# A change to a kernel

A Trainium2 kernel in raw Bass. Each change is traced through the code before it is run; then its result is given, and at the end why.

## The inputs

From the reference program:

~~~python
D_MODEL = 1024
BATCH = 1
SEQ = 256
DEPTH = 2
D_MIX = D_MODEL
ML_WIDTH = D_MIX // 2
ML_HEADS = 4
ML_HEAD_DIM = ML_WIDTH // ML_HEADS
RG_WIDTH = D_MIX - ML_WIDTH
RG_BLOCKS = 8
RG_BLOCK_DIM = RG_WIDTH // RG_BLOCKS
RG_C = 8.0
CONV_WIDTH = 4
CHUNK = 128
D_IN = 4 * ML_WIDTH + 2 * ML_HEADS + 2 * RG_WIDTH
D_FF_DENSE = ((8 * D_MODEL // 3 + 127) // 128) * 128
N_EXPERTS = 8
TOP_K = 2
D_FF_EXPERT = 7 * D_MODEL // 2
N_DENSE = (DEPTH + 1) // 2
N_MOE = DEPTH // 2
EPS = 1e-6
kernel_name = 'hybrid_mlstm_rglru_moe'
_drawn_inputs = setup_inputs
def setup_inputs(seed: int = 0) -> dict:
    key = jax.random.key(seed)
    ks = jax.random.split(key, 32)
    def nrm(k, shape, scale):
        return scale * jax.random.normal(k, shape, jnp.float32)
    def gain(k, shape):
        return 1.0 + 0.02 * jax.random.normal(k, shape, jnp.float32)
    f_bias = jnp.linspace(3.0, 6.0, ML_HEADS, dtype=jnp.float32)
    ml_b_if = jnp.concatenate([nrm(ks[3], (DEPTH, ML_HEADS), 0.1),
                               f_bias + nrm(ks[4], (DEPTH, ML_HEADS), 0.1)], axis=-1)
    u = jax.random.uniform(ks[10], (DEPTH, RG_WIDTH), jnp.float32, 0.9, 0.999)
    a0 = u ** (1.0 / RG_C)
    rg_lam = jnp.log(a0) - jnp.log1p(-a0)
    return {
        'x': nrm(ks[0], (BATCH, SEQ, D_MODEL), 1.0),
        'norm_mix_g': gain(ks[1], (DEPTH, D_MODEL)),
        'w_in': nrm(ks[2], (DEPTH, D_MODEL, D_IN), D_MODEL ** -0.5),
        'ml_b_if': ml_b_if,
        'ml_norm_g': gain(ks[5], (DEPTH, ML_WIDTH)),
        'rg_conv_w': nrm(ks[6], (DEPTH, CONV_WIDTH, RG_WIDTH), CONV_WIDTH ** -0.5),
        'rg_conv_b': nrm(ks[7], (DEPTH, RG_WIDTH), 0.01),
        'rg_w_a': nrm(ks[8], (DEPTH, RG_BLOCKS, RG_BLOCK_DIM, RG_BLOCK_DIM), RG_BLOCK_DIM ** -0.5),
        'rg_b_a': nrm(ks[9], (DEPTH, RG_WIDTH), 0.01),
        'rg_w_x': nrm(ks[11], (DEPTH, RG_BLOCKS, RG_BLOCK_DIM, RG_BLOCK_DIM), RG_BLOCK_DIM ** -0.5),
        'rg_b_x': nrm(ks[12], (DEPTH, RG_WIDTH), 0.01),
        'rg_lam': rg_lam,
        'rg_norm_g': gain(ks[13], (DEPTH, RG_WIDTH)),
        'w_out': nrm(ks[14], (DEPTH, D_MIX, D_MODEL), D_MIX ** -0.5),
        'norm_ffn_g': gain(ks[15], (DEPTH, D_MODEL)),
        'ffn_w_gate': nrm(ks[16], (N_DENSE, D_MODEL, D_FF_DENSE), D_MODEL ** -0.5),
        'ffn_w_up': nrm(ks[17], (N_DENSE, D_MODEL, D_FF_DENSE), D_MODEL ** -0.5),
        'ffn_w_down': nrm(ks[18], (N_DENSE, D_FF_DENSE, D_MODEL), D_FF_DENSE ** -0.5),
        'moe_w_router': nrm(ks[19], (N_MOE, D_MODEL, N_EXPERTS), D_MODEL ** -0.5),
        'moe_w_gate': nrm(ks[20], (N_MOE, N_EXPERTS, D_MODEL, D_FF_EXPERT), D_MODEL ** -0.5),
        'moe_w_up': nrm(ks[21], (N_MOE, N_EXPERTS, D_MODEL, D_FF_EXPERT), D_MODEL ** -0.5),
        'moe_w_down': nrm(ks[22], (N_MOE, N_EXPERTS, D_FF_EXPERT, D_MODEL), D_FF_EXPERT ** -0.5),
        'norm_final_g': gain(ks[23], (D_MODEL,)),
    }
def setup_inputs(seed=0):
    import zlib
    import numpy as np
    out = dict(_drawn_inputs(seed))
    spreads = {}
    factors = {'ml_norm_g': 2.922, 'rg_b_a': 21.59, 'rg_b_x': 10.694, 'norm_final_g': 8.479}
    for name, (base, spread) in spreads.items():
        noise = np.random.default_rng([zlib.crc32(name.encode()), seed]).standard_normal(out[name].shape)
        drawn = base * np.exp(spread * noise) if base else spread * noise
        out[name] = jnp.asarray(drawn.astype(out[name].dtype))
    for name, factor in factors.items():
        out[name] = (out[name] * factor).astype(out[name].dtype)
    return out
~~~

## The kernel

This version passes the check below. Parts that the changes do not touch are left out, as marked.

~~~python
from contextlib import ExitStack
import numpy as np
import concourse.bass as bass
from concourse import mybir
F32 = mybir.dt.float32
F32R = mybir.dt.float32r
I32 = mybir.dt.int32
U32 = mybir.dt.uint32
ALU = mybir.AluOpType
ACT = mybir.ActivationFunctionType
AX = mybir.AxisListType
P = 128
BANK = 512
RAW = 6
SPLIT = 3
UNIT = 2048
# ... lines 17 to 26 left out
def hybrid_kernel(nc, x, norm_mix_g, w_in, ml_b_if, ml_norm_g, rg_conv_w, rg_conv_b, rg_w_a, rg_b_a,
                  rg_w_x, rg_b_x, rg_lam, rg_norm_g, w_out, norm_ffn_g, ffn_w_gate, ffn_w_up,
                  ffn_w_down, moe_w_router, moe_w_gate, moe_w_up, moe_w_down, norm_final_g, out):
    _, S, D = x.shape
    LAYERS = w_in.shape[0]
    ML = ml_norm_g.shape[1]
    RG = rg_lam.shape[1]
# ... lines 34 to 39 left out
    TT = S // P
    KD = D // P
    KR = RG // P
    GB = rg_w_a.shape[2]
    CONV_PAD = TAPS - 1
    assert (LAYERS, TT, KD, KR, H, DH, E) == (2, 2, 8, 4, 4, P, 8)
    COLS = UNIT // KD
    MIX_UNITS = (4 * ML + 2 * RG) // COLS
    OUT_UNITS = D * D // (P * UNIT)
    FFN_STEPS = FD // COLS
    MIX0 = 0
    FFN0 = MIX0 + MIX_UNITS + OUT_UNITS
    MIX1 = FFN0 + 3 * FFN_STEPS
    MOE0 = MIX1 + MIX_UNITS + OUT_UNITS
    FB = FE // BANK
    ITEM_UNITS = 6 * FB
    OVER = E
    assert MIX_UNITS == 12 and OUT_UNITS == 4 and FFN_STEPS % 2 == 1 and ITEM_UNITS % RAW == 0
    with ExitStack() as ctx:
        def sb(name, shape, dt=F32):
            return ctx.enter_context(nc.sbuf_tensor(name, shape, dt))
# ... lines 61 to 76 stand in the diff
        small_lo = sb("small_lo", [P, SMALL + P], F32R)
        small_raw = sb("small_raw", [P, SMALL + P])
        smallT = sb("smallT", [E, S])
        ident = sb("ident", [P, P])
        tri = sb("tri", [P, P])
        ones = sb("ones", [P, P])
        last = sb("last", [P, P])
        acausal = sb("acausal", [P, P])
        iota = sb("iota", [P, P])
        block_a = sb("block_a", [P, KR, P])
        block_x = sb("block_x", [P, KR, P])
        gain_row = sb("gain_row", [P, D])
        if_bias = sb("if_bias", [P, LAYERS, 2 * H])
        arena = [sb(f"arena{i}", [P, 1024]) for i in range(10)]
        x_pad = sb("x_pad", [P, KR, S + CONV_PAD])
        PROWS = LAYERS * (2 * KD + (TAPS + 5) * KR)
        pcol = sb("pcol", [P, PROWS])
        sml = sb("sml", [P, 512])
        qT, kT, v_tok, sig_o, w_dec, decT, num_s, kwc, r_g, i_g = arena
        c4 = lambda t: t[:, :].rearrange("p (c h s) -> p c h s", c=TT, h=H)
        hv = lambda t: t.rearrange("p (h s) -> p h s", h=H)
        rv = lambda t: t[:, :].rearrange("p (k s) -> p k s", k=KR)
        hv4 = lambda bank: bank.rearrange("p (h s) -> p h s", h=H)
        num_s_half = lambda c: num_s[:, c * BANK:(c + 1) * BANK]
        kw_tok = kwc[:, 0:BANK].rearrange("p (h s) -> p h s", h=H)
        c_st = kwc[:, BANK:2 * BANK].rearrange("p (h s) -> p h s", h=H)
        xc = xn[:, 0, :].rearrange("p (k s) -> p k s", k=KR)
        gate_g = xn[:, 1, :].rearrange("p (k s) -> p k s", k=KR)
        silu_s = qT[:, :].rearrange("p (b n) -> p b n", b=2)
        hid = kT[:, :].rearrange("p (b n) -> p b n", b=2)
# ... lines 107 to 113 left out
        ssq, std, rstd = cols(TT), cols(TT), cols(TT)
# ... lines 115 to 155 left out
        ps = ctx.enter_context(nc.psum_tensor("ps", [P, 8, BANK], F32))
        SM = 2
        loaded = [sem(f"unit_loaded{i}") for i in range(RAW)]
        hi_done, lo_done = sem("unit_hi_done"), sem("unit_lo_done")
        used = sem("unit_used")
# ... lines 161 to 166 left out
        resid_ready, std_ready, xn_ready = sem("resid_ready"), sem("std_ready"), sem("xn_ready")
        xT_ps, u_hi_s, u_lo_s = sem("xT_in_psum"), sem("u_hi_s"), sem("u_lo_s")
        proj_out = sem("projection_evacuated")
        small_ps, smallT_s = sem("small_ps"), sem("smallT_s")
        acc_half = sem("acc_first_tile")
# ... lines 172 to 182 left out
        a_s, a2_s, sqrt_in, sqrt_out = sem("decay_s"), sem("decay_sq_s"), sem("sqrt_in"), sem("sqrt_out")
        ix_s, y_s = sem("gated_input_s"), sem("y_rg_raw_s")
# ... lines 185 to 198 left out
        def mix_cols(l, j):
            starts = [4 * ML + 2 * H, 0, ML, 2 * ML, 4 * ML + 2 * H + RG, 3 * ML]
            if j < MIX_UNITS:
                c = starts[j // 2] + COLS * (j % 2)
# ... lines 203 to 208 stand in the diff
                for w, t in ((rg_w_a, block_a), (rg_w_x, block_x)):
                    eng.dma_start(t[GB * h:GB * h + GB, :, GB * h:GB * h + GB],
# ... lines 211 to 213 left out
        def _(sp):
            def load(n, src, k, extra=0):
                if n >= RAW:
                    sp.wait_ge(lo_done, extra + (n - RAW + 1))
                sp.dma_start(unit3(raw[n % RAW], k), src).then_inc(loaded[n % RAW], 16)
            def mixer(l, base, first=0):
                for j in range(first, MIX_UNITS + OUT_UNITS):
                    load(base + j, mix_cols(l, j), KD if j < MIX_UNITS else 2)
            sp.dma_start(resid[:, :, :], x_v).then_inc(x_loaded, 16)
            mixer(0, MIX0)
            gate_v, up_v, down_v = deep(ffn_w_gate[0]), deep(ffn_w_up[0]), deep(ffn_w_down[0])
            load(FFN0, gate_v[:, :, 0:COLS], KD)
            load(FFN0 + 1, up_v[:, :, 0:COLS], KD)
            with sp.Fori(0, FFN_STEPS // 2) as it:
                for a in range(2):
                    n, i = FFN0 + 2 + 3 * a, it * 2 + (1 + a)
                    load(n, gate_v[:, :, bass.ds(i * COLS, COLS)], KD, it * 6)
                    load(n + 1, up_v[:, :, bass.ds(i * COLS, COLS)], KD, it * 6)
                    load(n + 2, down_v[:, bass.ds(it * 4 + 2 * a, 2), :], 2, it * 6)
            load(MIX1 - 1, down_v[:, 2 * FFN_STEPS - 2:2 * FFN_STEPS, :], 2)
            sp.wait_ge(gx_ps, 1)
            load_blocks(sp, 1)
            mixer(1, MIX1)
            sp.wait_ge(yml_s, LAYERS)
            sp.dma_start(gain_row[:, :], norm_final_g.partition_broadcast(P)).then_inc(final_loaded, 16)
            half = KD // 2
# ... lines 240 to 268 left out
            for t in range(TT):
                sp.dma_start(out_v[:, t, :], xn[:, t, :]).then_inc(out_s, 16)
            sp.wait_ge(out_s, 16 * TT)
        @block.gpsimd
        def _(pool):
# ... lines 274 to 292 left out
            for l in range(LAYERS):
                pool.wait_ge(conv_s, l + 1)
                pool.wait_ge(gx_read, l + 1)
                g.tensor_tensor(rv(i_g), rv(i_g), xc, ALU.mult).then_inc(ix_s, 1)
                pool.wait_ge(a_s, l + 1)
                g.tensor_tensor(kT[:, :], r_g[:, :], r_g[:, :], ALU.mult).then_inc(a2_s, 1)
                pool.wait_ge(y_s, l + 1)
                g.tensor_tensor(r_g[:, :], i_g[:, :], i_g[:, :], ALU.mult).then_inc(ysq_s, 1)
        @block.scalar
        def _(act):
# ... lines 303 to 311 stand in the diff
                        if t == 0:
                            act.wait_ge(x_loaded, 16)
                            act.wait_ge(consts_s, 1)
                    else:
                        act.wait_ge(resid_ready, 2 * m - 1 + t)
                    std_tile(t)
            def std_tile(t):
                act_own.after(act, a.activation(xn[:, t, :], resid[:, t, :], ACT.Square, accum_out=ssq[:, t:t + 1]))
                a.activation(std[:, t:t + 1], ssq[:, t:t + 1], ACT.Sqrt, bias=eps_c, scale=1.0 / D).then_inc(std_ready, 1)
            def norm_hi(m, l, which):
                act.wait_ge(pcol_s, 1)
                for b in range(4):
                    act.wait_ge(xT_ps, 4 * m + b + 1)
                    for k in (2 * b, 2 * b + 1):
                        ins = a.activation(u_hi[:, k, :], ps[:, 4 + b, (k % 2) * S:(k % 2) * S + S], ACT.Copy,
                                           scale=pc(l, which, k))
                    ins.then_inc(u_hi_s, 1)
            def mixer(l, base):
                if l == 0:
                    norm_std(0)
                    hi(base)
                    act.wait_ge(small_loaded, 16 * (3 + 2 * LAYERS))
                    act.wait_ge(small_zero, 1)
# ... lines 335 to 346 stand in the diff
                    tiles = bank.rearrange("p (k s) -> p k s", k=2)
                    by_tok = lambda t: t[:, :].rearrange("p (c n) -> p c n", c=TT)[:, :, second * COLS:(second + 1) * COLS]
                    if part == 0:
                        ins = a.copy(x_pad[:, 2 * second:2 * second + 2, CONV_PAD:], tiles)
                    elif part in (1, 2):
                        ins = a.copy((qT, kT)[part - 1][:, second * BANK:(second + 1) * BANK], bank)
                    elif part == 3:
                        ins = a.copy(by_tok(v_tok), tiles)
# ... lines 355 to 359 left out
                def recurrent_gate(out_t, bias):
                    for k in range(KR):
# ... lines 362 to 394 stand in the diff
                for c in range(TT):
                    act.wait_ge(dt_ps, 2 * l + c + 1)
                    ins = a.copy(decT[:, c * BANK:(c + 1) * BANK], ps[:, 4 + c, :])
                ins.then_inc(decT_s, 1)
                act.wait_ge(c_ps, l + 1)
                a.copy(c_st, ps[:, 3, :].rearrange("p (h s) -> p h s", h=H))
# ... lines 401 to 421 stand in the diff
            at = 0
# ... lines 423 to 426 left out
            sm = lambda i: small_raw[:, i * KD * E:(i + 1) * KD * E].rearrange("p (k n) -> p k n", k=KD)
# ... lines 428 to 435 left out
            mixer(0, MIX0)
            hi(FFN0)
            hi(FFN0 + 1)
            norm_std(1)
            norm_hi(1, 0, "ffn")
            def ffn_step(n, par, i, extra, turns, has_down):
                if has_down:
                    hi(n + 2, extra, turns)
                act.wait_ge(used, extra + n + 1)
# ... lines 445 to 448 left out
                hi(nxt, extra, turns)
                act.wait_ge(hid_s, i + 1)
                if has_down:
                    act.wait_ge(used, extra + n)
                a.copy(hid_hi[:, par, :], hid[:, par, :]).then_inc(hT_hi, 1)
# ... lines 454 to 475 left out
            with act.Fori(0, n_over + E) as j:
                ju, jt = j * ITEM_UNITS, j * (ITEM_UNITS // RAW)
                def silu(n, k, extra=0):
                    act.wait_ge(used, ju + extra + (n + 1))
                    act.wait_ge(mhid, j * FB + k)
                    a.activation(silu_s[:, 0, :], ps[:, 0, :], ACT.Silu).then_inc(msilu, 1)
                def hT(k):
                    act.wait_ge(mhT_ps, j * FB + k + 1)
                    a.copy(hid_hi[:, 0, :], ps[:, 2, :]).then_inc(mhT_hi, 1)
# ... lines 485 to 497 left out
                a.copy(slotT[:, :, :], ps[:, 7, 0:TT * P].rearrange("p (t s) -> p t s", t=TT)).then_inc(sT_s, 1)
# ... lines 499 to 514 left out
                for b in range(2):
                    act.wait_ge(used, ju + (MOE0 + ITEM_UNITS))
                    a.copy(y_hi[:, b * BANK:(b + 1) * BANK], ps[:, 3 + b, :]).then_inc(yh_s, 1)
# ... lines 518 to 521 left out
        def _(dve):
            v = nc.vector
            own = lambda ins: dve_own.after(dve, ins)
# ... lines 525 to 537 stand in the diff
                        ins = v.scalar_tensor_tensor(u_lo[:, k, :], ps[:, 4 + b, (k % 2) * S:(k % 2) * S + S],
                                                     pc(l, which, k), u_hi[:, k, :].bitcast(F32), ALU.mult, ALU.subtract)
                    ins.then_inc(u_lo_s, 1)
            def log1p(z, s_, s2, p):
                own(v.tensor_scalar(s_, z, 2.0, None, ALU.add))
                own(v.reciprocal(s_, s_))
# ... lines 544 to 546 left out
                for n in (13, 11, 9, 7, 5, 3):
                    own(v.scalar_tensor_tensor(p, p, 1.0 / n, s2, ALU.add, ALU.mult))
                own(v.scalar_tensor_tensor(p, p, 1.0, s_, ALU.add, ALU.mult))
# ... lines 550 to 555 stand in the diff
                    ins = v.tensor_tensor(r, ps[:, bank + 2 * t + h, :], r, ALU.add)
                ins.then_inc(resid_ready, 1)
# ... lines 558 to 574 stand in the diff
                                    bc(if_bias[:, l, :], 1, [P, TT, 2 * H]), ALU.add))
                ig, fg = z_if[:, :, 0:H], z_if[:, :, H:2 * H]
                c2 = lambda t: t.rearrange("p (c h) -> p c h", c=TT)
                v.scalar_tensor_tensor(c2(nabs), fg, -1.0, fg, ALU.mult, ALU.min).then_inc(nabs_s, 1)
                v.scalar_tensor_tensor(lam_n, pcs(l, "lam"), -1.0, pcs(l, "lam"), ALU.mult, ALU.min).then_inc(lamn_s, 1)
                dve.wait_ge(ef_s, l + 1)
# ... lines 581 to 594 stand in the diff
                v.tensor_tensor(decT[:, :].rearrange("p (n s) -> p n s", s=P), bc(ident[:, :], 1, [P, TT * H, P]),
                                bc(r_in, 2, [P, TT * H, P]), ALU.mult).then_inc(diag_s, 1)
                dve.wait_ge(proj_out, l * MIX_UNITS + 2)
                for j in range(TAPS):
                    for k in range(KR):
                        row = x_pad[:, k, j:j + S]
                        tap = pc(l, "conv", j * KR + k)
                        if j == 0:
                            ins = v.tensor_scalar(xc[:, k, :], row, tap, pc(l, "conv_b", k), ALU.mult, ALU.add)
                        else:
                            ins = v.scalar_tensor_tensor(xc[:, k, :], row, tap, xc[:, k, :], ALU.mult, ALU.add)
# ... lines 606 to 612 stand in the diff
                own(ins)
                own(v.tensor_reduce(cmax, w_dec[:, :].rearrange("p (n s) -> p n s", s=P), AX.X, ALU.max))
# ... lines 615 to 621 stand in the diff
                own(v.tensor_tensor(m_run[:, H:2 * H], cmax[:, H:2 * H], m_prev, ALU.max))
                v.tensor_tensor(exp_in[:, 0:H], r_in[:, 0:H], sel_out[:, 0:H], ALU.subtract)
                v.tensor_tensor(exp_in[:, H:2 * H], m_prev, m_run[:, H:2 * H], ALU.subtract)
                v.scalar_tensor_tensor(exp_in[:, 2 * H:4 * H], b_cum, -1.0, m_run, ALU.mult,
# ... lines 626 to 632 stand in the diff
                    w = w_dec[:, c * BANK:(c + 1) * BANK]
                    ins = v.scalar_tensor_tensor(w, ps[:, 6 + c, :], float(DH) ** -0.5, w, ALU.mult, ALU.mult)
                ins.then_inc(dec_s, 1)
                dve.wait_ge(kt_ps, l + 1)
# ... lines 637 to 649 stand in the diff
                own(v.tensor_tensor(hv(num_s_half(1)), hv4(ps[:, 4, :]), bc(isc, 2, [P, H, P]), ALU.mult))
                v.tensor_tensor(num_s_half(1), ps[:, 7, :], num_s_half(1), ALU.add)
                own(v.tensor_tensor(den[:, H:2 * H], den[:, H:2 * H], qn, ALU.add))
                own(v.scalar_tensor_tensor(den, den, -1.0, den, ALU.mult, ALU.max))
                own(v.tensor_tensor(den, den, exp_out[:, 2 * H:4 * H], ALU.max))
                own(v.reciprocal(den, den))
                v.tensor_tensor(hv(num_s_half(0)), hv4(ps[:, 6, :]), bc(den[:, 0:H], 2, [P, H, P]), ALU.mult)
# ... lines 657 to 688 stand in the diff
                                    u_hi[:, 2 * b:2 * b + 2, :].bitcast(F32), ALU.subtract).then_inc(yT_lo, 1)
                lo(base + 16)
                dve.wait_ge(used, base + 14)
                for t in range(TT):
                    for h in range(2):
                        r = resid[:, t, h * BANK:(h + 1) * BANK]
# ... lines 695 to 710 stand in the diff
                dve.wait_ge(used, extra + (n + 2))
# ... lines 712 to 714 left out
                lo(nxt, extra)
                dve.wait_ge(hT_hi, i + 1)
                v.tensor_tensor(hid_lo[:, par, :], hid[:, par, :], hid_hi[:, par, :].bitcast(F32),
                                ALU.subtract).then_inc(hT_lo, 1)
                lo(nxt + 1, extra)
            ffn_step(FFN0, 0, 0, 0, False)
# ... lines 721 to 733 stand in the diff
            def slots(q):
# ... lines 735 to 752 left out
            v.tensor_tensor(chosen, hot1, hot2, ALU.add).then_inc(chosen_s, 1)
# ... lines 754 to 756 left out
            own(v.tensor_scalar(slot_of[:, :, 0:E], topf, -1.0, None, ALU.add))
            slots(slice(0, 1))
            v.tensor_scalar(slot_of[:, :, E:2 * E], topf, -1.0 - P, None, ALU.add)
            v.memset(tabf, 0.0)
            own(v.tensor_scalar(ov, ps[:, SM, 32:32 + E], float(P), None, ALU.is_gt))
            own(v.tensor_tensor_scan(ovc, ov, zero8, 0.0, ALU.add, ALU.add))
# ... lines 763 to 792 left out
            def scatter_add(j, q):
                for n, b in enumerate(SCATTER):
# ... lines 795 to 797 left out
                    v.scalar_tensor_tensor(r, ps[:, b, :], gate2[:, t, q], r, ALU.mult, ALU.add).then_inc(sc_add, 1)
            gather_lo(0)
            with dve.Fori(0, n_over + E) as j:
# ... lines 801 to 803 left out
                def mult(n, k, extra=0):
                    dve.wait_ge(used, ju + extra + (n + 1))
                    dve.wait_ge(msilu, j * FB + (k + 1))
                    v.tensor_tensor(hid[:, 0, :], silu_s[:, 0, :], ps[:, 1, :], ALU.mult).then_inc(mhid, 1)
                def hT(k):
                    dve.wait_ge(mhT_hi, j * FB + (k + 1))
                    v.tensor_tensor(hid_lo[:, 0, :], ps[:, 2, :], hid_hi[:, 0, :].bitcast(F32), ALU.subtract).then_inc(mhT_lo, 1)
# ... lines 811 to 841 left out
                for b in range(2):
                    dve.wait_ge(yh_s, j * 2 + (b + 1))
                    v.tensor_tensor(y_lo[:, b * BANK:(b + 1) * BANK], ps[:, 3 + b, :],
                                    y_hi[:, b * BANK:(b + 1) * BANK].bitcast(F32), ALU.subtract).then_inc(yl_s, 1)
# ... lines 846 to 848 left out
            for t in range(TT):
                dve.wait_ge(std_ready, 9 + t)
                own(v.reciprocal(rstd[:, t:t + 1], std[:, t:t + 1]))
                v.scalar_tensor_tensor(xn[:, t, :], resid[:, t, :], rstd[:, t:t + 1], gain_row[:, :],
                                       ALU.mult, ALU.mult).then_inc(fin_s, 1)
        @block.tensor
        def _(pe):
# ... lines 856 to 862 left out
                return ins
# ... lines 864 to 870 stand in the diff
            def norm_T(m):
                for t in range(TT):
                    pe.wait_ge(xn_ready, 2 * m + t + 1)
                    for k in range(KD):
                        c = (k % 2) * S + t * P
# ... lines 876 to 883 stand in the diff
                ins.then_inc(small_ps, 1)
            def small_back(i, signal):
                pe.wait_ge(smallT_s, i)
# ... lines 887 to 897 stand in the diff
            def by_token(n, bank):
                ready(n)
                w = split(n, KD)
                for t in range(TT):
                    for k in range(KD):
                        ins = triple(ps[:, bank, t * COLS:(t + 1) * COLS], lambda a: u_[a][:, k, t * P:(t + 1) * P],
                                     lambda a: w(a)[:, k, :], k == 0, k == KD - 1)
                ins.then_inc(used, 1)
            def rows_product(n, x_of, bank, first, final, tiles=TT, half=False):
                w = split(n, 2)
                for t in range(tiles):
                    for r in range(2):
                        for h in range(2):
                            ins = triple(ps[:, bank + 2 * t + h, :], lambda a: x_of(a, r, t),
                                         lambda a: w(a)[:, r, h * BANK:(h + 1) * BANK],
                                         first and r == 0, final and r == 1)
                    if half and t == 0:
                        ins.then_inc(acc_half, 1)
# ... lines 916 to 925 stand in the diff
                    (by_token if j // 2 in (3, 5) else by_column)(base + j, j % 2)
# ... lines 927 to 934 left out
                for c in range(TT):
                    ins = T.matmul(ps[:, 4 + c, :], ones[:, :], decT[:, c * BANK:(c + 1) * BANK], start=True, stop=True)
# ... lines 937 to 941 left out
                pe.wait_ge(proj_out, l * MIX_UNITS + 6)
                head = lambda t, h, c: t[:, h * S + c * P:h * S + (c + 1) * P]
                col = lambda b, h: ps[:, b, h * P:(h + 1) * P]
                for c in range(TT):
                    for h in range(H):
                        ins = T.matmul(col(6 + c, h), head(qT, h, c), head(kT, h, c), start=True, stop=True)
                ins.then_inc(qk_ps, 1)
                for h in range(H):
                    ins = T.transpose(col(3, h), head(kT, h, 0), ident[:, :])
# ... lines 951 to 955 left out
                for k in range(KR):
# ... lines 957 to 971 left out
                pe.wait_ge(proj_out, l * MIX_UNITS + 8)
# ... lines 973 to 994 left out
                for t in range(TT):
                    for k in range(KR):
                        ins = T.matmul(ps[:, SM, 48 + t:49 + t], rv(r_g)[:, k, t * P:(t + 1) * P], ones[:, 0:1],
                                       start=k == 0, stop=k == KR - 1)
# ... lines 999 to 1001 left out
                pe.wait_ge(proj_out, (l + 1) * MIX_UNITS)
                def out_unit(j, bank):
                    ready(base + j)
                    row = ((j - MIX_UNITS) * 2 + ML // P) % KD
                    rows_product(base + j, lambda a, r, t: u_[a][:, row + r, t * P:(t + 1) * P], bank, j % 2 == 0, j % 2 == 1,
                                 half=j == MIX_UNITS + OUT_UNITS - 1)
# ... lines 1008 to 1021 left out
            T.transpose(ps[:, 4, 0:PROWS], prow[0:PROWS, :], ident[0:PROWS, 0:PROWS]).then_inc(rows_T, 1)
# ... lines 1023 to 1029 stand in the diff
                rows_product(n, lambda a, r, t: hid_[a][:, par, r * S + t * P:r * S + (t + 1) * P], 4, first, final,
                             half=final)
            def ffn_step(n, par, i, first, extra=0):
                pe.wait_ge(silu_done, i - 1)
                by_column(n, par, extra)
# ... lines 1035 to 1041 stand in the diff
            with pe.Fori(1, FFN_STEPS // 2) as it:
                for b in range(2):
                    ffn_step(FFN0 + 2 + 3 * b, 1 - b, it * 2 + (1 + b), False, it * 6)
# ... lines 1045 to 1052 stand in the diff
            T.matmul(ps[:, SM, 16 + E:16 + 2 * E], ones[:, :], chosen[:, 0, :], start=True, stop=False)
            T.matmul(ps[:, SM, 16 + E:16 + 2 * E], tri[:, :], chosen[:, 1, :], start=False, stop=True)
            T.matmul(ps[:, SM, 32:32 + E], ones[:, :], chosen[:, 0, :], start=True, stop=False)
            T.matmul(ps[:, SM, 32:32 + E], ones[:, :], chosen[:, 1, :], start=False, stop=True).then_inc(pos_ps, 1)
            def gather(count):
                pe.wait_ge(slots_s, count + 1)
                for b in range(2):
                    for k in range(4 * b, 4 * b + 4):
                        for t in range(TT):
                            ins = T.matmul(ps[:, 5 + b, (k % 4) * P:(k % 4) * P + P], xn[:, t, k * P:(k + 1) * P],
                                           slot1h[:, t, :], start=t == 0, stop=t == TT - 1)
                    ins.then_inc(gat_ps, 1)
            def scatter():
                for n, b in enumerate((5, 6, 7, 2)):
                    t, h = n // 2, n % 2
                    T.matmul(ps[:, b, :], slotT[:, t, :], y_hi[:, h * BANK:(h + 1) * BANK], start=True, stop=False)
                    T.matmul(ps[:, b, :], slotT[:, t, :], y_lo[:, h * BANK:(h + 1) * BANK], start=False,
# ... lines 1070 to 1074 left out
            with pe.Fori(0, n_over + E) as j:
                ju = j * ITEM_UNITS
                half = KD // 2
                def half_depth(n, bank, a, extra):
                    ready(n, ju + extra)
                    w = split(n, half)
                    for k in range(half):
                        ins = triple(ps[:, bank, :], lambda x_: u_[x_][:, half * a + k, 0:P], lambda x_: w(x_)[:, k, :],
                                     a == 0 and k == 0, a == 1 and k == half - 1)
                    ins.then_inc(used, 1)
# ... lines 1085 to 1148 left out
~~~

## The check

Each version is built for the chip and then run in the instruction-level simulator with its race detector on. The run must end, and the outputs must be finite and agree with the reference within bounds. A version can fail by a data race, a semaphore race, a deadlock, NaN or inf, wrong values, a read of memory that it has not written, or a refusal by the build. The simulator fills memory that was never written with NaN and refuses most reads of bytes that still belong to an earlier tile.

## Change 1, to the kernel above

~~~diff
--- before.py
+++ after.py
@@ -61,16 +61,15 @@
         def sem(name):
             return ctx.enter_context(nc.semaphore(name))
         raw = [sb(f"raw{i}", [P, UNIT]) for i in range(RAW)]
-        w_hi = [sb(f"w_hi{i}", [P, UNIT], F32R) for i in range(SPLIT)]
-        w_lo = [sb(f"w_lo{i}", [P, UNIT], F32R) for i in range(SPLIT)]
+        w_hi = [sb(f"w_hi{i}", [P, UNIT], F32R) for i in range(SPLIT + 1)]
+        w_lo = [sb(f"w_lo{i}", [P, UNIT], F32R) for i in range(SPLIT + 1)]
         resid = sb("resid", [P, TT, D])
         xn = sb("xn", [P, TT, D])
         u_hi = sb("u_hi", [P, KD, S], F32R)
         u_lo = sb("u_lo", [P, KD, S], F32R)
-        hid_hi = sb("hid_hi", [P, 2, BANK], F32R)
-        hid_lo = sb("hid_lo", [P, 2, BANK], F32R)
-        y_hi = sb("y_hi", [P, D], F32R)
-        y_lo = sb("y_lo", [P, D], F32R)
+        hid_hi = w_hi[SPLIT][:, 0:2 * BANK].rearrange("p (b n) -> p b n", b=2)
+        hid_lo = w_hi[SPLIT][:, 2 * BANK:].rearrange("p (b n) -> p b n", b=2)
+        y_hi, y_lo = w_lo[SPLIT][:, 0:D], w_lo[SPLIT][:, D:2 * D]
         slotT = sb("slotT", [P, TT, P], F32R)
         SMALL = 3 * KD * E
         small_hi = sb("small_hi", [P, SMALL + P], F32R)
@@ -203,6 +202,16 @@
                 return deep(w_in[l])[:, :, c:c + COLS]
             r = ((j - MIX_UNITS) * 2 + ML // P) % KD
             return deep(w_out[l])[:, r:r + 2, :]
+        def pair(n):
+            for base in (MIX0, MIX1):
+                if 0 <= n - base < MIX_UNITS + OUT_UNITS:
+                    return (1, 2, 0, SPLIT)[(n - base) % (SPLIT + 1)]
+            return n % SPLIT
+        def pair_free(n):
+            for base in (MIX0, MIX1):
+                if SPLIT <= n - base < MIX_UNITS + OUT_UNITS:
+                    return n - SPLIT
+            return n - SPLIT + 1
         unit3 = lambda t, k: t[:, :].rearrange("p (k n) -> p k n", k=k)
         def load_blocks(eng, l):
             for h in range(2):
@@ -303,9 +312,9 @@
             a = nc.scalar
             def hi(n, extra=0, turns=0):
                 act.wait_ge(loaded[n % RAW], turns * 16 + 16 * (n // RAW + 1))
-                if n >= SPLIT:
-                    act.wait_ge(used, extra + (n - SPLIT + 1))
-                a.copy(w_hi[n % SPLIT][:, :], raw[n % RAW][:, :]).then_inc(hi_done, 1)
+                if pair_free(n) > 0:
+                    act.wait_ge(used, extra + pair_free(n))
+                a.copy(w_hi[pair(n)][:, :], raw[n % RAW][:, :]).then_inc(hi_done, 1)
             def norm_std(m):
                 for t in range(TT):
                     if m == 0:
@@ -335,12 +344,12 @@
                     a.copy(small_hi[:, :], small_raw[:, :]).then_inc(small_hi_s, 1)
                     norm_hi(0, 0, "mix")
                     hi(base + 1)
-                    hi(base + 2)
                 else:
                     hi(base + 1)
-                    hi(base + 2)
                     norm_std(2 * l)
                     norm_hi(2 * l, l, "mix")
+                hi(base + 2)
+                hi(base + 3)
                 def evac(j):
                     act.wait_ge(used, base + j + 1)
                     bank, part, second = ps[:, j % 2, :], j // 2, j % 2
@@ -362,33 +371,33 @@
                         ins = a.activation(rv(out_t)[:, k, :], ps[:, 4 + k // 2, (k % 2) * S:(k % 2) * S + S], ACT.Sigmoid,
                                            bias=pc(l, bias, k))
                     return ins
-                hi(base + 3)
                 evac(0)
+                hi(base + 4)
                 act.wait_ge(nabs_s, l + 1)
                 a.activation(e_f, nabs, ACT.Exp).then_inc(ef_s, 1)
                 act.wait_ge(lamn_s, l + 1)
                 a.activation(lam_e, lam_n, ACT.Exp).then_inc(lame_s, 1)
                 for j in range(1, 5):
-                    hi(base + j + 3)
                     evac(j)
+                    hi(base + j + 4)
                 act.wait_ge(expin_s, l + 1)
                 a.activation(exp_out, exp_in, ACT.Exp).then_inc(expout_s, 1)
                 act.wait_ge(wm_s, l + 1)
                 a.activation(w_dec[:, :], w_dec[:, :], ACT.Exp).then_inc(wexp_s, 1)
-                hi(base + 8)
                 evac(5)
+                hi(base + 9)
                 act.wait_ge(ga_ps, l + 1)
                 recurrent_gate(r_g, "b_a").then_inc(ga_read, 1)
-                hi(base + 9)
                 evac(6)
+                hi(base + 10)
                 act.wait_ge(gx_ps, l + 1)
                 recurrent_gate(i_g, "b_x").then_inc(gx_read, 1)
                 act.wait_ge(conv_s, l + 1)
                 for k in range(KR):
                     ins = a.activation(x_pad[:, k, CONV_PAD:], rv(r_g)[:, k, :], ACT.Tanh, scale=decay[:, k:k + 1])
                 act_own.after(act, ins)
-                hi(base + 10)
                 evac(7)
+                hi(base + 11)
                 for k in range(KR):
                     ins = a.activation(rv(r_g)[:, k, :], rv(r_g)[:, k, :], ACT.Exp, scale=lam_c[:, k:k + 1])
                 ins.then_inc(a_s, 1)
@@ -401,21 +410,20 @@
                 a.copy(n_st, ps[:, SM, 32:32 + H]).then_inc(c_s, 1)
                 act.wait_ge(sqrt_in, l + 1)
                 a.activation(kT[:, :], kT[:, :], ACT.Sqrt).then_inc(sqrt_out, 1)
-                hi(base + 11)
                 evac(8)
                 hi(base + 12)
                 evac(9)
+                hi(base + 13)
                 act.wait_ge(hsq_s, l + 1)
                 a.activation(hstd, hsq, ACT.Sqrt, bias=eps_c, scale=1.0 / DH).then_inc(hstd_s, 1)
-                hi(base + 13)
                 evac(10)
                 hi(base + 14)
                 evac(11)
+                hi(base + 15)
                 act.wait_ge(yrg_s, l + 1)
                 a.copy(u_hi[:, 4:8, :], rv(kT)).then_inc(yr_hi, 1)
                 act.wait_ge(ssq_ps, l + 1)
                 a.activation(std_rg, ps[:, SM, 48:48 + TT], ACT.Sqrt, bias=eps_c, scale=1.0 / RG).then_inc(rgstd_s, 1)
-                hi(base + 15)
                 for b in range(2):
                     act.wait_ge(yT_ps, 2 * l + b + 1)
                     a.copy(u_hi[:, 2 * b:2 * b + 2, :], ps[:, 4 + b, :].rearrange("p (k s) -> p k s", k=2)).then_inc(yT_hi, 1)
@@ -525,13 +533,13 @@
             bc = lambda ap, axis, shape: ap.unsqueeze(axis).broadcast_to(shape)
             def lo(n, extra=0):
                 dve.wait_ge(hi_done, extra + (n + 1))
-                v.tensor_tensor(w_lo[n % SPLIT][:, :], raw[n % RAW][:, :], w_hi[n % SPLIT][:, :].bitcast(F32),
+                v.tensor_tensor(w_lo[pair(n)][:, :], raw[n % RAW][:, :], w_hi[pair(n)][:, :].bitcast(F32),
                                 ALU.subtract).then_inc(lo_done, 1)
-            def norm(m, l, which):
-                for t in range(TT):
-                    dve.wait_ge(std_ready, 2 * m + t + 1)
-                    own(v.reciprocal(rstd[:, t:t + 1], std[:, t:t + 1]))
-                    v.tensor_scalar(xn[:, t, :], resid[:, t, :], rstd[:, t:t + 1], None, ALU.mult).then_inc(xn_ready, 1)
+            def norm_tile(m, t):
+                dve.wait_ge(std_ready, 2 * m + t + 1)
+                own(v.reciprocal(rstd[:, t:t + 1], std[:, t:t + 1]))
+                v.tensor_scalar(xn[:, t, :], resid[:, t, :], rstd[:, t:t + 1], None, ALU.mult).then_inc(xn_ready, 1)
+            def norm_lo(m, l, which):
                 for b in range(4):
                     dve.wait_ge(u_hi_s, 4 * m + b + 1)
                     for k in (2 * b, 2 * b + 1):
@@ -550,6 +558,15 @@
             def transpose_small(i):
                 dve.wait_ge(small_ps, i)
                 v.tensor_copy(smallT[:, :], ps[0:E, 3, 0:S]).then_inc(smallT_s, 1)
+            def add_and_norm(m, last_unit):
+                dve.wait_ge(acc_half, m)
+                add_tile(0, 4)
+                dve.wait_ge(resid_ready, 2 * m - 1)
+                norm_tile(m, 0)
+                dve.wait_ge(used, last_unit + 1)
+                add_tile(1, 4)
+                dve.wait_ge(resid_ready, 2 * m)
+                norm_tile(m, 1)
             def add_tile(t, bank):
                 for h in range(2):
                     r = resid[:, t, h * BANK:(h + 1) * BANK]
@@ -558,17 +575,17 @@
             def mixer(l, base):
                 if l == 0:
                     lo(base)
-                    norm(0, 0, "mix")
+                    for t in range(TT):
+                        norm_tile(0, t)
+                    norm_lo(0, 0, "mix")
                     dve.wait_ge(small_hi_s, 1)
                     v.tensor_tensor(small_lo[:, :], small_raw[:, :], small_hi[:, :].bitcast(F32),
                                     ALU.subtract).then_inc(small_lo_s, 1)
                     lo(base + 1)
-                    lo(base + 2)
                 else:
-                    lo(base + 1)
-                    lo(base + 2)
-                    norm(2 * l, l, "mix")
+                    norm_lo(2 * l, l, "mix")
                 transpose_small(l + 1)
+                lo(base + 2)
                 lo(base + 3)
                 dve.wait_ge(gates_ps, l + 1)
                 own(v.tensor_tensor(z_if, ps[:, SM, 0:TT * 2 * H].rearrange("p (c n) -> p c n", c=TT),
@@ -581,14 +598,14 @@
                 log1p(e_f, ls_a, ls_b, ls_c)
                 own(v.tensor_scalar(c2(ls_a), fg, 0.0, None, ALU.min))
                 v.scalar_tensor_tensor(log_f, ls_c, -2.0, ls_a, ALU.mult, ALU.add).then_inc(logf_s, 1)
-                lo(base + 4)
+                lo(base + 5)
                 dve.wait_ge(lame_s, l + 1)
                 log1p(lam_e, lam_a, lam_b, decay)
                 own(v.tensor_scalar(lam_a, pcs(l, "lam"), -1.0, 0.0, ALU.mult, ALU.max))
                 own(v.scalar_tensor_tensor(lam_b, decay, 2.0, lam_a, ALU.mult, ALU.add))
                 v.tensor_scalar(decay, lam_b, 8.0, None, ALU.mult)
                 v.tensor_scalar(lam_c, lam_b, -8.0, None, ALU.mult)
-                lo(base + 5)
+                lo(base + 6)
                 dve.wait_ge(cum_ps, l + 1)
                 own(v.tensor_copy(b_cum, ps[:, SM, 16:16 + TT * H]))
                 own(v.tensor_tensor(c2(r_in), ig, c2(b_cum), ALU.subtract))
@@ -606,7 +623,7 @@
                     if j < TAPS - 1:
                         own(ins)
                 ins.then_inc(conv_s, 1)
-                lo(base + 6)
+                lo(base + 7)
                 dve.wait_ge(r_ps, l + 1)
                 for c in range(TT):
                     ins = v.tensor_tensor(c4(w_dec)[:, c], hv4(ps[:, 4 + c, :]), bc(acausal[:, :], 1, [P, H, P]), ALU.add)
@@ -615,7 +632,7 @@
                 own(v.tensor_scalar(m_run[:, 0:H], cmax[:, 0:H], 0.0, None, ALU.max))
                 v.tensor_copy(sel_in[:, 0:H], m_run[:, 0:H])
                 v.tensor_copy(sel_in[:, H:2 * H], b_cum[:, 0:H]).then_inc(sel_s, 1)
-                lo(base + 7)
+                lo(base + 8)
                 dve.wait_ge(sel_ps, l + 1)
                 own(v.tensor_copy(sel_out, ps[:, SM, 24:24 + 2 * H]))
                 own(v.tensor_tensor(m_prev, sel_out[:, 0:H], sel_out[:, H:2 * H], ALU.add))
@@ -626,7 +643,7 @@
                                        ALU.subtract).then_inc(expin_s, 1)
                 v.tensor_tensor(w_dec[:, :].rearrange("p (n s) -> p n s", s=P), w_dec[:, :].rearrange("p (n s) -> p n s", s=P),
                                 bc(m_run, 2, [P, TT * H, P]), ALU.subtract).then_inc(wm_s, 1)
-                lo(base + 8)
+                lo(base + 9)
                 dve.wait_ge(wexp_s, l + 1)
                 dve.wait_ge(qk_ps, l + 1)
                 for c in range(TT):
@@ -637,13 +654,19 @@
                 dve.wait_ge(expout_s, l + 1)
                 own(v.tensor_scalar(exp_out[:, 0:H], exp_out[:, 0:H], float(DH) ** -0.5, None, ALU.mult))
                 v.tensor_tensor(kw_tok, hv4(ps[:, 3, :]), bc(exp_out[:, 0:H], 2, [P, H, P]), ALU.mult).then_inc(kw_s, 1)
-                lo(base + 9)
+                lo(base + 10)
                 dve.wait_ge(dec_s, l + 1)
                 own(v.tensor_reduce(den, w_dec[:, :].rearrange("p (n s) -> p n s", s=P), AX.X, ALU.add))
-                lo(base + 10)
+                lo(base + 11)
                 dve.wait_ge(a2_s, l + 1)
                 v.scalar_tensor_tensor(rv(kT), rv(kT), 1.0, x_pad[:, :, CONV_PAD:], ALU.add, ALU.mult).then_inc(sqrt_in, 1)
-                lo(base + 11)
+                lo(base + 12)
+                dve.wait_ge(sqrt_out, l + 1)
+                dve.wait_ge(ix_s, l + 1)
+                own(v.tensor_tensor(i_g[:, :], i_g[:, :], kT[:, :], ALU.mult))
+                for k in range(KR):
+                    ins = v.tensor_tensor_scan(rv(kT)[:, k, :], rv(r_g)[:, k, :], rv(i_g)[:, k, :], 0.0, ALU.mult, ALU.add)
+                own(ins)
                 dve.wait_ge(inter_ps, l + 1)
                 isc = exp_out[:, H:2 * H]
                 v.tensor_tensor(qn, ps[:, SM, 36:36 + H], isc, ALU.mult)
@@ -657,32 +680,25 @@
                 own(v.tensor_tensor(hv(num_s_half(1)), hv(num_s_half(1)), bc(den[:, H:2 * H], 2, [P, H, P]), ALU.mult))
                 own(v.tensor_tensor(decT[:, :], num_s[:, :], num_s[:, :], ALU.mult))
                 v.tensor_reduce(hsq, decT[:, :].rearrange("p (n s) -> p n s", s=P), AX.X, ALU.add).then_inc(hsq_s, 1)
-                lo(base + 12)
-                dve.wait_ge(sqrt_out, l + 1)
-                dve.wait_ge(ix_s, l + 1)
-                own(v.tensor_tensor(i_g[:, :], i_g[:, :], kT[:, :], ALU.mult))
-                for k in range(KR):
-                    ins = v.tensor_tensor_scan(rv(kT)[:, k, :], rv(r_g)[:, k, :], rv(i_g)[:, k, :], 0.0, ALU.mult, ALU.add)
-                own(ins)
+                lo(base + 13)
                 dve.wait_ge(proj_out, l * MIX_UNITS + 10)
                 v.tensor_tensor(rv(i_g), rv(kT), gate_g, ALU.mult).then_inc(y_s, 1)
                 dve.wait_ge(y_s, l + 1)
                 v.tensor_tensor(rv(kT), rv(i_g), bc(pcs(l, "rgn"), 2, [P, KR, S]), ALU.mult).then_inc(yrg_s, 1)
-                lo(base + 13)
+                lo(base + 14)
                 dve.wait_ge(hstd_s, l + 1)
                 own(v.reciprocal(hrstd, hstd))
                 own(v.tensor_tensor(num_s[:, :].rearrange("p (n s) -> p n s", s=P), num_s[:, :].rearrange("p (n s) -> p n s", s=P),
                                     bc(hrstd, 2, [P, TT * H, P]), ALU.mult))
                 nv = num_s[:, :].rearrange("p (c n) -> p c n", c=TT)
                 own(v.tensor_tensor(nv, nv, bc(gain_row[:, l * ML:(l + 1) * ML], 1, [P, TT, ML]), ALU.mult))
-                lo(base + 14)
+                lo(base + 15)
                 dve.wait_ge(yr_hi, l + 1)
                 v.tensor_tensor(u_lo[:, 4:8, :], rv(kT), u_hi[:, 4:8, :].bitcast(F32), ALU.subtract).then_inc(yr_lo, 1)
                 dve.wait_ge(proj_out, (l + 1) * MIX_UNITS)
                 v.tensor_tensor(num_s[:, :], num_s[:, :], sig_o[:, :], ALU.mult).then_inc(yml_s, 1)
                 dve.wait_ge(rgstd_s, l + 1)
                 own(v.reciprocal(rstd_rg, std_rg))
-                lo(base + 15)
                 for b in range(2):
                     dve.wait_ge(yT_hi, 2 * l + b + 1)
                     v.tensor_tensor(u_lo[:, 2 * b:2 * b + 2, :], ps[:, 4 + b, :].rearrange("p (k s) -> p k s", k=2),
@@ -695,16 +711,12 @@
                         ins = v.scalar_tensor_tensor(r, ps[:, 2 * t + h, :], rstd_rg[:, t:t + 1], r, ALU.mult, ALU.add)
                 own(ins)
                 lo(base + 17)
-                dve.wait_ge(acc_half, 2 * l + 1)
-                add_tile(0, 4)
-                dve.wait_ge(used, base + 16)
-                add_tile(1, 4)
-                dve.wait_ge(resid_ready, 4 * l + 2)
+                add_and_norm(2 * l + 1, base + 15)
             dve.wait_ge(rows_T, 1)
             v.tensor_copy(pcol[:, :], ps[:, 4, 0:PROWS]).then_inc(pcol_s, 1)
             dve.wait_ge(pcol_s, 1)
             mixer(0, MIX0)
-            norm(1, 0, "ffn")
+            norm_lo(1, 0, "ffn")
             def ffn_step(n, par, i, extra, has_down):
                 if has_down:
                     lo(n + 2, extra)
@@ -721,13 +733,10 @@
             with dve.Fori(0, FFN_STEPS // 2) as it:
                 for b in range(2):
                     ffn_step(FFN0 + 2 + 3 * b, (1 + b) % 2, it * 2 + (1 + b), it * 6, True)
-            dve.wait_ge(acc_half, 2)
-            add_tile(0, 4)
-            dve.wait_ge(used, MIX1)
-            add_tile(1, 4)
-            dve.wait_ge(resid_ready, 4)
+            lo(MIX1 + 1)
+            add_and_norm(2, MIX1 - 1)
             mixer(1, MIX1)
-            norm(3, 1, "ffn")
+            norm_lo(3, 1, "ffn")
             v.memset(y_hi[:, :].bitcast(F32), 0.0)
             v.memset(y_lo[:, :].bitcast(F32), 0.0)
             v.memset(slotT[:, :, :].bitcast(F32), 0.0).then_inc(moe_zero, 1)
@@ -864,7 +873,7 @@
             u_ = (u_hi, u_lo)
             hid_ = (hid_hi, hid_lo)
             def split(n, k):
-                w = unit3(w_hi[n % SPLIT], k), unit3(w_lo[n % SPLIT], k)
+                w = unit3(w_hi[pair(n)], k), unit3(w_lo[pair(n)], k)
                 return lambda a: w[a]
             def ready(n, extra=0):
                 pe.wait_ge(lo_done, extra + (n + 1))
@@ -876,8 +885,10 @@
                         ins = T.transpose(ps[:, 4 + k // 2, c:c + P], xn[:, t, k * P:(k + 1) * P], ident[:, :])
                         if t == TT - 1 and k % 2:
                             ins.then_inc(xT_ps, 1)
-            def small_product(which):
+            def small_product(which, m):
                 for k in range(KD):
+                    if k % 2 == 0:
+                        pe.wait_ge(u_lo_s, 4 * m + k // 2 + 1)
                     c = (which * KD + k) * E
                     ins = triple(ps[:, 3, 0:S], lambda a: u_[a][:, k, :],
                                  lambda a: (small_hi, small_lo)[a][:, c:c + P], k == 0, k == KD - 1, False)
@@ -887,11 +898,13 @@
                 for t in range(TT):
                     ins = T.transpose(ps[:, SM, t * E:(t + 1) * E], smallT[:, t * P:(t + 1) * P], ident[0:E, 0:E])
                 ins.then_inc(signal, 1)
-            def by_column(n, bank, extra=0):
+            def by_column(n, bank, extra=0, norm=None):
                 ready(n, extra)
                 w = split(n, KD)
                 for c in range(2):
                     for k in range(KD):
+                        if norm is not None and c == 0 and k % 2 == 0:
+                            pe.wait_ge(u_lo_s, 4 * norm + k // 2 + 1)
                         ins = triple(ps[:, bank, c * S:(c + 1) * S], lambda a: u_[a][:, k, :],
                                      lambda a: w(a)[:, k, c * P:(c + 1) * P], k == 0, k == KD - 1, False)
                 ins.then_inc(used, 1)
@@ -916,10 +929,9 @@
                 ins.then_inc(used, 1)
             def mixer(l, base):
                 norm_T(2 * l)
-                pe.wait_ge(u_lo_s, 8 * l + 4)
                 if l == 0:
                     pe.wait_ge(small_lo_s, 1)
-                small_product(l)
+                small_product(l, 2 * l)
                 def unit(j):
                     if j >= 2:
                         pe.wait_ge(proj_out, l * MIX_UNITS + j - 1)
@@ -1023,7 +1035,6 @@
             pe.wait_ge(pcol_s, 1)
             mixer(0, MIX0)
             norm_T(1)
-            pe.wait_ge(u_lo_s, 8)
             def down(n, par, i, first=False, final=False, extra=0):
                 ready(n, extra)
                 pe.wait_ge(hT_lo, i + 1)
@@ -1035,7 +1046,7 @@
                 pe.wait_ge(hid_s, i - 1)
                 by_column(n + 1, 2 + par, extra)
                 down(n + 2, 1 - par, i - 1, first=first, extra=extra)
-            by_column(FFN0, 0)
+            by_column(FFN0, 0, norm=1)
             by_column(FFN0 + 1, 2)
             ffn_step(FFN0 + 2, 1, 1, True)
             ffn_step(FFN0 + 5, 0, 2, False)
@@ -1045,8 +1056,7 @@
             down(MIX1 - 1, 0, FFN_STEPS - 1, final=True)
             mixer(1, MIX1)
             norm_T(3)
-            pe.wait_ge(u_lo_s, 16)
-            small_product(2)
+            small_product(2, 3)
             small_back(LAYERS + 1, logit_ps)
             pe.wait_ge(chosen_s, 1)
             T.matmul(ps[:, SM, 16:16 + E], tri[:, :], chosen[:, 0, :], start=True, stop=True)
~~~

### Trace

1. The diff, in order.
 - Buffers: `w_hi` and `w_lo` go from 3 to 4 entries of 8 KiB per partition. `hid_hi`, `hid_lo` become views of `w_hi[3]`; `y_hi`, `y_lo` become views of `w_lo[3]`.
 - `pair(n)` and `pair_free(n)` choose the buffer pair and the `used` threshold.
 - ACT `hi` uses both. Mixer `hi` calls move one unit ahead, most after the `evac`.
 - DVE `lo` uses `pair`; `norm` splits into `norm_tile` and `norm_lo`; `add_and_norm` is new.
 - DVE mixer `lo` calls are renumbered; the `tensor_tensor_scan` block moves ahead of `inter_ps`.
 - DVE after the FFN loop: `lo(MIX1 + 1)` and `add_and_norm(2, MIX1 - 1)`.
 - PE: `split` uses `pair`; the bulk `u_lo_s` waits become waits per pair of k in `small_product` and in `by_column(..., norm=1)`.

2. Space. Two buffers of 8 KiB are added (16 KiB) and four of 4 KiB are removed (16 KiB). Net growth is zero. The views keep their F32R dtype and shapes: 1024 columns as [P, 2, 512] twice, and [P, 1024] twice.

3. Does `pair` hand out a buffer still in use? In mixer 0, units 0, 1, 2, 3, 4 get pairs 1, 2, 0, 3, 1. `pair_free(3)` is 0, and pair 3 is fresh. `pair_free(4)` is 1, and unit 0 was the last user of pair 1: `used` >= 1 covers it. Unit 15 gets pair 3 and waits 12; unit 11 is covered. FFN unit 16 is 16 % 3 = 1 with threshold 14; pair 1 was last read by unit 12. Unit 17 (pair 2) waits 15, last user 13. Unit 18 (pair 0) waits 16, last user 14. D_FF_DENSE is 2816, so FFN_STEPS is 11 and MIX1 is 49. Unit 49 has pair 1 under both numberings (49 % 3 = 1), with threshold 47 after unit 46. Unit 52 (pair 3) waits 49. MOE0 is 65: pair 2, threshold 63, last user 62. Every handover is covered.

4. Do the views collide with weights? `hid_hi` is first written after ACT waits for unit 16's `used` value of 17, later than unit 15's 16. The hi of unit 52 waits `used` >= 49, which includes `down(MIX1 - 1, ...)`, the last FFN reader of both hid views. The memset of `y_hi` follows `add_and_norm(3, 64)`, which waits `used` >= 65, after unit 64 read `w_lo[3]`. MoE units use n % 3, hence never pair 3. These accesses are ordered.

5. The per-pair norm waits. `norm_lo` increments `u_lo_s` once for each b, after k = 2b and 2b+1. For norm 1, `by_column` waits 4 + k // 2 + 1: 5, 6, 7, 8. The first column pass covers all k, so the second and unit 17 need no more. `small_product(2, 3)` waits 13 to 16. All match the increments.

6. The ACT `hi` sequence in mixer 0. `hi(base)`, `hi(base + 1)`, `hi(base + 2)`, `hi(base + 3)`, then `evac(0)`, `hi(base + 4)`, the loop j = 1 to 4 giving 5 to 8, then 9, 10, 11, 12, 13, 14, 15. `hi(FFN0)` and `hi(FFN0 + 1)` follow. That is 0 to 17 without a gap, so `hi_done` reaches 18.

7. The DVE `lo` sequence must be gapless too, because `lo_done` is a plain count and `ready(n)` waits `lo_done` >= n + 1. For l = 0 the new code runs `lo(base)`, `lo(base + 1)`, then after `transpose_small(l + 1)` it runs `lo(base + 2)`, `lo(base + 3)`. The next call is the one after `log_f`, renumbered from `lo(base + 4)` to `lo(base + 5)`. Next come 6, 7, 8, 9, 10, 11, 12, 13, 14, 15, then `lo(base + 16)` and `lo(base + 17)`. Is `lo(base + 4)` elsewhere? The lines between `lo(base + 3)` and `lo(base + 5)` are all printed: `gates_ps`, `z_if`, `nabs`, `lam_n`, `ef_s`, `log1p(e_f...)`, `log_f`. None calls `lo`. The old code made the call in both layers; the new code makes it in neither.

8. First consequence. After `lo(3)`, `lo_done` is 4. `lo(5)` waits `hi_done` >= 6 and raises `lo_done` to 5, so `ready(4)` passes on unit 5's increment. Unit 4 then multiplies with `w_lo[1]`, still holding unit 0's residue. That is a stale correction term: finite and small, since the residue is only what the F32R copy rounds away. Is it a race? Unit 4's hi was done before `hi_done` reached 6, and the next writer of `w_lo[1]` is `lo(8)`, behind `used` >= 5. Those accesses are ordered.

9. Do raw reloads break? `load(10)` waits `lo_done` >= 5, which now means `lo(5)`, and `hi(4)` precedes that. `load(11)` waits 6, meaning `lo(6)`, after `lo(5)` has read `raw[5]`. The shift only delays the loads.

10. Next, the count by hand. From unit 5 on, `lo(n)` leaves `lo_done` at n instead of n + 1, so `ready(n)` needs `lo(n + 1)`. Out unit 15 needs 16, given by `lo(16)`, whose hi waits `used` >= 14: satisfiable. Unit 16 needs 17, given by `lo(17)`, which DVE issues before `add_and_norm(1, 15)`. That too can be met. Total increments so far: units 0 to 3 and 5 to 17, which is 17.

11. Unit 17. PE runs `by_column(FFN0 + 1, 2)`, whose `ready(17)` waits `lo_done` >= 18. DVE has gone through `norm_lo(1, 0, "ffn")` and entered `ffn_step(FFN0, 0, 0, 0, False)`. `has_down` is False, so `lo(n + 2, extra)` is skipped. Its next line is `dve.wait_ge(used, extra + (n + 2))` = 18, meaning unit 17 must be finished on PE. The following increment, `lo(nxt, extra)`, comes after that wait. PE waits for DVE's eighteenth `lo_done`, and DVE waits for PE's eighteenth `used`. Only `lo` increments `lo_done` in the printed code, and only DVE runs it, so nothing else releases either.

12. The moved scan block. It waits `sqrt_out` and `ix_s`; ACT raises `sqrt_out` after `c_s`, from `c_ps`, and DVE has already issued `kw_s` and `sqrt_in`. The PE lines around `inter_ps` are partly left out; nothing printed makes a cycle here.

13. Forecast. The stale `w_lo` in unit 4 comes earlier in time, but is only visible in outputs, and the run cannot reach its outputs. The missing `lo(base + 4)` leaves `lo_done` one short, and the PE/DVE cycle at unit 17 is met on every schedule, unless an earlier interleaving already stalls for the same reason. A hang is expected.

Verdict before the run: it deadlocks (chance of passing: 3 in 100).

### Result

The version failed with a data race.

~~~text
PsumBankConflict: PSUM bank conflict (core 0): PE WRITE(ps) and the earlier DVE READ(ps) both use PSUM bank 6, partitions 0-31, and nothing orders them: the earlier instruction is DVE instruction #138 and engine PE is only synchronized with DVE instructions through #137.
Prior Instruction I-1393 : DVE TensorTensor wait:S[unit_used]>=16 out=[dt.float32@resid_set+1024:[[2048, 128], [1, 512]]] in=[dt.float32@ps_set+3072:[[4096, 128], [1, 512]], dt.float32@resid_set+1024:[[2048, 128], [1, 512]]] op=AluOpType.add 
Current Instruction I-2955 :  PE Matmult out=[dt.float32@ps_set+3072:[[4096, 128], [1, 128]]] in=[dt.float32@ident_set:[[128, 128], [1, 128]], dt.float32@xn_set+512:[[2048, 128], [1, 128]]] start_tensor_calc=True stop_tensor_calc=True is_transpose=True tile_size=(128, 128) tile_position=(0, 0) 
~~~

## Trying a fix

The message names a PE transpose, `xn_set+512` (tile 0, k = 4), writing bank 6 (`ps_set+3072`), unordered after DVE #138: `add_tile(1, 4)`, h = 0, reading bank 6 behind `used` >= 16. PE knows DVE only through #137. The change's `add_and_norm` issues `norm_tile(m, 0)` before `add_tile(1, 4)`, so `xn_ready` 2m + 1 releases `norm_T`, whose tile-0 transposes reach banks 6 and 7 while those are still being added. The old `norm` followed both adds. PE needs `resid_ready` >= 2m before k = 4; waiting there leaves banks 4 and 5 and the early norm untouched. This holds for m = 1, 2, 3. Steps 7 to 11 also stand: `lo(base + 4)` is missing in both layers; unit 17 would hang next. It belongs after `lo(base + 3)`.

~~~diff
--- before.py
+++ after.py
@@ -588,4 +588,5 @@
                 lo(base + 2)
                 lo(base + 3)
+                lo(base + 4)
                 dve.wait_ge(gates_ps, l + 1)
                 own(v.tensor_tensor(z_if, ps[:, SM, 0:TT * 2 * H].rearrange("p (c n) -> p c n", c=TT),
@@ -882,4 +883,6 @@
                     pe.wait_ge(xn_ready, 2 * m + t + 1)
                     for k in range(KD):
+                        if m > 0 and t == 0 and k == KD // 2:
+                            pe.wait_ge(resid_ready, 2 * m)
                         c = (k % 2) * S + t * P
                         ins = T.transpose(ps[:, 4 + k // 2, c:c + P], xn[:, t, k * P:(k + 1) * P], ident[:, :])
~~~

Each `add_and_norm(m, ...)` raises `resid_ready` to 2m after its bank 7 read, so the new wait orders both reads before the transposes. `add_tile(1, 4)` needs only earlier PE units, so no cycle arises. The restored `lo` needs `hi(base + 4)`, hence `used` >= base + 1, the threshold the old `lo(base + 3)` had there. Counts become gapless and unit 17 can start. The main risk is a hidden fault in layer 1 or the MoE part. Chance of passing: 85 in 100.

The patched version passed the check.

The run confirms both hunks together, neither of them alone, and the patched version was not run on a chip. The wait is a real order, a cure; it gives up only the overlap of tile 0's bank 6 and 7 transposes with `add_tile(1, 4)`. "needs only earlier PE units" is false: `norm_tile(m, 0)` before it waits `std_ready` from ACT. Issuing both adds before `norm_tile(m, 0)` would also serve, without the early norm.

## Why change 1 failed

The deciding rule is in the Trainium skill's PSUM page: two engines may not touch one bank and quadrant at once, and the hardware does not arbitrate. Before the change, `dve.wait_ge(resid_ready, 4 * l + 2)` and the `norm` after it protected these banks. A chip can be harmed, by a collision or by transposes overwriting the sums; not run there.

The trace in hindsight. No step visited `add_and_norm` against `norm_T`. Step 1 names the function and step 4 uses only its `used` wait. Step 5 recounts `u_lo_s` but never `xn_ready`, whose meaning changed when `norm` was split. It was left unchecked that "tile 0 normed" frees only banks 4 and 5, while `ps[:, 4 + k // 2, c:c + P]` at t = 0 reaches all four banks. That line and the read `ps[:, bank + 2 * t + h, :]` in `add_tile` are printed.

Step 13's "The missing `lo(base + 4)` leaves `lo_done` one short, and the PE/DVE cycle at unit 17 is met on every schedule" ranked the hang first. PE runs `norm_T(1)` before `by_column(FFN0, 0, norm=1)`, so the conflict comes earlier.

The hang itself recounts correctly: units 0 to 3 and 5 to 17 are 17 increments, against `ready(17)` needing 18. It is likely but was not seen in a run. The patched version adds `lo(base + 4)`, so it lacks that fault.

To carry over. When a change publishes a tile earlier so that the next stage can start, list every PSUM bank and quadrant the woken engine touches, and check that every other engine's earlier access there is ordered before that touch.
